# A change to a kernel

A Trainium2 kernel in raw Bass. Each change is traced through the code before it is run; then its result is given, and at the end why.

## The inputs

From the reference program:

~~~python
D_MODEL = 1024
BATCH = 1
SEQ = 256
DEPTH = 2
DEC_BATCH = 8
DEC_SEQ = 8
PAST_LEN = 1024
PAGE_SIZE = 128
HEAD_DIM = 64
ATTN_W = D_MODEL // 2
N_Q_HEADS = ATTN_W // HEAD_DIM
N_KV_HEADS = N_Q_HEADS // 4
Q_GROUP = N_Q_HEADS // N_KV_HEADS
KV_W = N_KV_HEADS * HEAD_DIM
WINDOW = 128
BLOCK = 128
ROT_DIM = HEAD_DIM // 4
ROPE_THETA = 500000.0
SSM_W = D_MODEL - ATTN_W
SSM_GROUP_CH = 16
N_SSM_GROUPS = SSM_W // SSM_GROUP_CH
SSM_STATE = 64
DT_MIN = 1e-3
DT_MAX = 1e-1
MIX_W = ATTN_W + SSM_W
IN_W = ATTN_W + 2 * KV_W + ATTN_W + 2 * SSM_W
SPLIT_IDX = (ATTN_W, ATTN_W + KV_W, ATTN_W + 2 * KV_W, 2 * ATTN_W + 2 * KV_W,
             2 * ATTN_W + 2 * KV_W + SSM_W)
EPS = 1e-6
NEG_INF = -1e30
kernel_name = "hymba_swa_sink_s5_adaln_step"
~~~

The reference program's inputs, by name, type and shape:

~~~text
x_prompt: float32 [1, 256, 1024]
x_sample: float32 [8, 8, 1024]
cache_k: float32 [2, 8, 128, 2, 64]
cache_v: float32 [2, 8, 128, 2, 64]
state_ssm_re: float32 [2, 8, 32, 64]
state_ssm_im: float32 [2, 8, 32, 64]
c_prompt: float32 [1, 1024]
c_sample: float32 [8, 1024]
norm_g: float32 [2, 1024]
w_ada: float32 [2, 1024, 3072]
b_ada: float32 [2, 3072]
w_in: float32 [2, 1024, 2304]
attn_sinks: float32 [2, 8]
ssm_a_re: float32 [2, 32, 64]
ssm_a_im: float32 [2, 32, 64]
ssm_log_dt: float32 [2, 32]
ssm_b_re: float32 [2, 32, 64, 16]
ssm_b_im: float32 [2, 32, 64, 16]
ssm_c_re: float32 [2, 32, 16, 64]
ssm_c_im: float32 [2, 32, 16, 64]
ssm_d: float32 [2, 32, 16]
w_glu: float32 [2, 512, 512]
b_glu: float32 [2, 512]
w_out: float32 [2, 1024, 1024]
final_g: float32 [1024]
~~~

## The kernel

This version passes the check below. Parts that the changes do not touch are left out, as marked.

~~~python
from contextlib import ExitStack
import numpy as np
import concourse.bass as bass
from concourse import mybir
from concourse.alu_op_type import AluOpType as ALU
F32 = mybir.dt.float32
F32R = mybir.dt.float32r
ACT = mybir.ActivationFunctionType
AX = mybir.AxisListType
P = 128
D = 1024
KT = D // P
DEPTH = 2
SEQ = 256
NB = 8
T = 8
NS = NB * T
TOK = SEQ + NS
J = TOK // T
JP = SEQ // T
PAD = 16
NPAIR = 2 * J + PAD
HD = 64
NQ = 4
KV = 2
WIN = 128
COL_K, COL_V, COL_ZA, COL_U, COL_ZS = 512, 640, 768, 1280, 1792
NI = 16
GC = 16
NST = 64
G = 2 * NI
MT = 4
# ... lines 33 to 35 left out
CT = 1 + NB
# ... lines 37 to 53 left out
AROW = 32
# ... lines 55 to 58 left out
QUADS = ((("q1", 1, 0), ("za0", 1, 1), ("za2", 0, 4), ("zs0", 1, 2), ("zs3", 0, 5), ("out3", 1, 3)),
         (("za2", 1, 4), ("zs3", 1, 5)))
QUAD_LOADS = ({"q1": 0, "za2": 1, "zs0": 2, "zs3": 3, "glu1": 4, "out5": 5}, {"za0": 0, "glu1": 1})
# ... lines 62 to 68 stand in the diff
def chunk_units(x):
    return [f"ss{4 * x + n}" if x < 4 else f"gate{4 * x - 16 + n}" for n in range(4)]
# ... lines 71 to 80 left out
LAST_PROJ_JOBS = ["yT4", "yT5"]
LAST_JOBS = ["yT0", "yT1", "yT2", "rmsF", "yT3"]
# ... lines 83 to 89 stand in the diff
def work_jobs():
# ... lines 91 to 101 stand in the diff
        jobs += [(l, x) for x in (("kcT0", "kcT1", "rope3", "rope4", "vT", "K0") if l == 0 else
                                  ("kcT0", "kcT1", "K0", "rope3", "rope4", "vT"))]
        if ahead:
            jobs.append((l + 1, "at1"))
        jobs += [(l, x) for x in ("ktok", "sc00", "sc01", *[f"y{n}" for n in range(4)],
                                  "sc10", "sc11", "sc12", "sc13", "ss0", "ss1", "at4", "state")]
        if ahead:
            jobs.append((l + 1, "at2"))
        jobs += [(l, x) for x in ("PT0", "PT1", "PT2", "PT3", "at5", "PT4", "PT5", "PTc", "PTn", "pv0", "pv1", "pvs")]
        if ahead:
            jobs.append((l + 1, "at3"))
    return jobs + [(DEPTH, job) for job in LAST_JOBS]
# ... lines 114 to 141 left out
class Ring:
# ... lines 143 to 149 left out
    def bank(self, l, job):
        return self.banks[self._at(l, job)[0]]
# ... lines 152 to 154 left out
    def ready(self, l, job):
        b, k = self._at(l, job)
        return self._filled[b], k + 1
    def taken(self, l, job):
        b, k = self._at(l, job)
        return self._emptied[b], k + 1
    def filled(self, l, job):
        return self._filled[self._at(l, job)[0]]
    def emptied(self, l, job):
        return self._emptied[self._at(l, job)[0]]
class Steps:
    def __init__(self, eng, sem):
        self.eng, self.sem, self.n = eng, sem, 0
    def add(self, ins):
        self.n += 1
        ins.then_inc(self.sem, 1)
    def wait(self):
        self.eng.wait_ge(self.sem, self.n)
# ... lines 173 to 197 left out
def build(nc, a, out):
    ctx = ExitStack()
    with ctx:
        def sb(name, shape, dt=F32):
            return ctx.enter_context(nc.sbuf_tensor(name, shape, dt))
        def sem(name):
            return ctx.enter_context(nc.semaphore(name))
# ... lines 205 to 238 left out
        WB = R2[:, :].rearrange("p (n r i q) -> p n r i q", n=4, r=2, i=4)
# ... lines 240 to 244 left out
        h0 = R3[:, 1024:1024 + 2 * P].rearrange("p (r q) -> p r q", r=2)
# ... lines 246 to 268 left out
        stage = hn[:, :, :].rearrange("p a b -> p (a b)")[:, 0:4 * P].rearrange("p (n q) -> p n q", n=4)
        ga = sb("ga", [P, MT, TOK])
        gs = sb("gs", [P, MT, TOK])
# ... lines 272 to 278 left out
        epsb = sb("epsb", [P, 1])
        warm = sb("warm", [P, 1])
        sm = sb("sm", [P, 3, 5, 8])
# ... lines 282 to 334 left out
        kv_stored, state_stored, cache_copied, y_stored = (sem(n) for n in
                                                            ("kv_stored", "state_stored", "cache_copied", "y_stored"))
# ... lines 337 to 339 left out
        work = Ring(banks[3:8], [sem(f"work_filled{b}") for b in range(5)],
                    [sem(f"work_emptied{b}") for b in range(5)], work_jobs())
        def normed_at(l, k):
            return (norm_done, l * (KT - 1) + k + 1) if k < KT - 1 else work.taken(l, "rb")
# ... lines 344 to 349 stand in the diff
        ssm_exp = sem("ssm_exp")
        ssm_val = sem("ssm_val")
# ... lines 352 to 363 left out
        max_ready, p_exp, p_ready = sem("max_ready"), sem("p_exp"), sem("p_ready")
# ... lines 365 to 371 left out
        def _(sp):
# ... lines 373 to 375 left out
            def load(l, unit):
# ... lines 377 to 384 left out
                elif kind in ("q", "za"):
                    for kv in reversed(range(KV)):
                        c0 = (0 if kind == "q" else COL_ZA) + kv * NQ * HD + m * HD
                        src = a["w_in"][l, :, c0:c0 + HD].rearrange("(k p) c -> p k c", p=P)
# ... lines 389 to 393 left out
                elif kind == "glu":
                    src = a["w_glu"][l, :, m * 2 * P:(m + 1) * 2 * P].rearrange("(k p) c -> p k c", p=P)
                    sp.dma_start(dst.rearrange("p (k c) -> p k c", k=MT), src).then_inc(landed, 16)
                else:
                    for kv in range(KV):
                        r0 = kv * NQ * HD
                        src = a["w_out"][l, r0:r0 + NQ * HD, m * P:(m + 1) * P].rearrange("(k p) c -> p k c", p=HD)
                        sp.dma_start(tiles[kv * HD:(kv + 1) * HD, 0:MT, :], src).then_inc(landed, 16)
                    src = a["w_out"][l, MT * P:, m * P:(m + 1) * P].rearrange("(k p) c -> p k c", p=P)
                    sp.dma_start(tiles[:, MT:KT, :], src).then_inc(landed, 16)
            def caches(l):
# ... lines 405 to 408 left out
                for r, name in enumerate(("state_ssm_re", "state_ssm_im")):
                    src = a[name][own].rearrange("o b (i h) p -> (o b i) (h p)", h=2)
# ... lines 411 to 415 left out
            def skew(l, s):
                if s == 0:
                    sp.wait_ge(zeros_set, 4)
                    sp.wait_ge(*work.taken(l, "K0"))
# ... lines 420 to 438 left out
            def y_turns(l):
                for n in range(4):
                    sp.wait_ge(*work.taken(l, f"y{n}"))
# ... lines 442 to 444 left out
                sp.wait_ge(y_out, (l + 1) * 128)
                sp.wait_ge(skew_in, (l + 1) * 2 * T * 16)
# ... lines 447 to 452 stand in the diff
                    .then_inc(vcache_in, 16)
            sp.dma_start(crow[0:1, :], a["c_prompt"]).then_inc(cond_in, 16)
# ... lines 455 to 488 left out
            for own, unit in UNITS[14:]:
# ... lines 490 to 498 left out
                if unit in QUAD_LOADS[l]:
                    load_quad(l, QUAD_LOADS[l][unit])
# ... lines 501 to 512 stand in the diff
                return nc.tensor.matmul(out_, lhsT, rhs, start=start, stop=stop, skip_group_check=free)
            pe.wait_ge(const_in, 16)
# ... lines 515 to 535 left out
            def turn_inputs_B():
                pe.wait_ge(b_in, 16 * 2)
                for n in range(2):
                    b = proj.bank(0, f"BT{n}")
                    for c in range(8):
                        src = Braw[:, n * 8 + c:2048:GC]
# ... lines 542 to 572 left out
                    ins = mm(work.bank(l, "rb")[:, tile * P:tile * P + rows],
                             rstd[0:rows, 0, tile:tile + 1].to_broadcast([rows, P]), ident[0:rows, 0:rows], True, True)
                ins.then_inc(work.filled(l, "rb"), 1)
            def modulation(l, unit):
# ... lines 577 to 581 left out
                src = place(l, unit)
# ... lines 583 to 617 left out
            def project_two(l, jobs, tiles, together):
                for job, k in [(job, k) for k in tiles for job in jobs] if together else \
                        [(job, k) for job in jobs for k in tiles]:
                    if k == 0:
                        pe.wait_ge(used_of(l, job), uses_at(l, job))
                        pe.wait_ge(*proj.room(l, job))
                    if together or job == jobs[0]:
                        pe.wait_ge(h_ready, l * KT + k + 1)
                    o, cols = proj.bank(l, job)[:, 0:TOK], slice(k * P, (k + 1) * P)
                    ins = hi_passes(o, job, k, cols, k, k == 0)
                    if k == KT - 1:
                        ins.then_inc(hi_used, 1)
                    ins = lo_pass(o, job, k, cols, k, k == KT - 1)
                    if k == KT - 1:
                        ins.then_inc(proj.filled(l, job), 1)
            def rope(l, n):
# ... lines 634 to 637 left out
                pe.wait_ge(*proj.taken(l, f"q{n}" if n < 4 else "k"))
                mm(work.bank(l, job)[:, 0:TOK], rot, qraw[:, n % 2, :], True, True).then_inc(work.filled(l, job), 1)
            def turn_B(l, n):
                job, r, q = f"WB{n}", n % 2, n // 2
                pe.wait_ge(*work.room(l, job))
                pe.wait_ge(wb_ready, l * 8 + n + 1)
                b = work.bank(l, job)
                for i in range(4):
                    ins = nc.tensor.transpose(b[:, i * P:(i + 1) * P], WB[:, q, r, i, :], ident)
                ins.then_inc(work.filled(l, job), 1)
            def values(l):
                pe.wait_ge(*proj.taken(l, "v"))
# ... lines 650 to 654 left out
            for l in range(DEPTH):
                if l == 0:
                    pe.wait_ge(*work.taken(0, "cT"))
                    for m in range(4):
                        modulation(0, f"ss{m}")
                    sum_squares(0, "rms", 1)
# ... lines 661 to 664 left out
                            turn_modulation(0, 0)
                    turn_inputs_B()
# ... lines 667 to 685 stand in the diff
                    turn_B(l, n)
                for m in range(2, 4):
                    project(l, f"u{m}")
                for n in TURNED_AFTER[l].get("u3", ()):
                    turn_B(l, n)
                for m in range(4):
# ... lines 692 to 695 left out
                    for n in TURNED_AFTER[l].get(f"q{m}", ()):
                        turn_B(l, n)
                    if m == 2:
                        pe.wait_ge(h0_in, l * 32 + 32)
                        pe.wait_ge(*work.room(l, "h0"))
                        for r in range(2):
                            ins = nc.tensor.transpose(work.bank(l, "h0")[:, r * P:(r + 1) * P], h0[:, r, :], ident)
                        ins.then_inc(work.filled(l, "h0"), 1)
# ... lines 704 to 706 left out
                for n in range(8):
                    job, r, q = f"S{n}", n % 2, n // 2
                    pe.wait_ge(*work.room(l, job))
                    pe.wait_ge(*work.taken(l, f"WB{n}"))
# ... lines 711 to 721 left out
                def kernels():
                    pe.wait_ge(g_ready, l + 1)
                    pe.wait_ge(blocks_set, 2)
                    pe.wait_ge(*work.room(l, "K0"))
                    for n in range(4):
                        for r in range(2):
                            for q in range(4):
                                i = 4 * q + n
                                ins = mm(work.bank(l, "K0")[q * 2 * GC:(q + 1) * 2 * GC, n * P:(n + 1) * P],
                                         Bblk[:, r, i].rearrange("p h c -> p (h c)"),
                                         Gm[:, r, i, 0:T].rearrange("p t c -> p (t c)"), r == 0, r == 1, True)
                    ins.then_inc(work.filled(l, "K0"), 1)
                if l:
                    kernels()
                project(l, "k")
                rope(l, 3)
# ... lines 738 to 747 stand in the diff
                pe.wait_ge(*work.room(l, "ktok"))
                pe.wait_ge(*work.taken(l, "rope4"))
# ... lines 750 to 755 left out
                for kv in range(KV):
                    rows = slice(kv * HD, (kv + 1) * HD)
# ... lines 758 to 831 left out
                def turn_probabilities(tiles):
                    for n in tiles:
# ... lines 834 to 836 left out
                        for i in range(NQ):
                            src = P0[:, kv, i, :] if n < 2 else P1[:, kv, i, (n // 2 - 1) * P:(n // 2) * P]
# ... lines 839 to 941 left out
        def _(act):
# ... lines 943 to 957 left out
            def inputs_B():
                for n in range(2):
                    act.wait_ge(*proj.ready(0, f"BT{n}"))
                    src = proj.bank(0, f"BT{n}")[:, :].rearrange("p (c w) -> p w c", c=8)
# ... lines 962 to 968 left out
            def inputs_C():
                for n in range(4):
                    l, r = n // 2, n % 2
                    act.wait_ge(*work.ready(0, f"CT{n}"))
                    for h in range(2):
                        rows = slice(h * NST, (h + 1) * NST)
                        src = work.bank(0, f"CT{n}")[rows, :].rearrange("p (i h c) -> p i h c", h=2, c=GC)[:, :, h, :]
# ... lines 976 to 980 left out
                step.wait()
# ... lines 982 to 987 left out
            fn(zz[:, 3, :], rowsT[:, P + 2 * W:P + 3 * W], ACT.Exp).then_inc(ssm_val, 1)
            act.wait_ge(ssm_exp, 2)
            fn(zz[:, 6, :], zz[:, 4, :], ACT.Exp).then_inc(ssm_val, 1)
            def hi_part(l, n):
                unit = DENSE[n]
                act.wait_ge(loaded_of(l, unit), loads_at(l, unit))
                if n >= HL or l:
                    act.wait_ge(hi_used, l * len(DENSE) + n - HL + 1)
                fn(w_hi[:, n % HL, :], place(l, unit), ACT.Copy).then_inc(hi_done, 1)
            def root(l, job):
                act.wait_ge(*work.ready(l, job))
                fn(rstd[:, 0, 0:3], work.bank(l, job)[:, 0:3], ACT.Sqrt, bias=epsb[:, 0:1]).then_inc(rstd_raw, 1)
            act.wait_ge(mean_set, 3)
            def modulation_rows(l, x):
                unit = f"ss{4 * x + 3}" if x < 4 else f"gate{4 * x - 13}"
                act.wait_ge(used_of(l, unit), uses_at(l, unit))
                n = AM_JOBS.index((l, f"am{x}"))
                if n:
                    before, job = AM_JOBS[n - 1]
                    act.wait_ge(*work.ready(before, f"at{job[2:]}"))
                fn(arow_of(l, x), ada.bank(l, f"am{x}")[:, :], ACT.Copy).then_inc(ada.emptied(l, f"am{x}"), 1)
            def fetch_table():
                step.add(fn(warm[:, 0:1], epsb[:, 0:1], ACT.Sqrt))
# ... lines 1011 to 1016 stand in the diff
                    ssm_sines()
                    modulation_rows(0, 1)
# ... lines 1019 to 1036 stand in the diff
                        if k >= 2:
                            act.wait_ge(h_ready, l * KT + k - 1)
                        fn(hf[:, k % 2, 0:SEQ], xn(k)[:, 0:SEQ], ACT.Identity,
                           scale=mod[:, KT + k, 0:1], bias=mod[:, k, 0:1]).then_inc(hp_done, 1)
                    for k in (pair, pair + 1):
                        act.wait_ge(hs_done, l * KT + k + 1)
                        act.wait_ge(hp_done, l * KT + k + 1)
                        fn(h_hi[:, k, :], hf[:, k % 2, :], ACT.Copy).then_inc(hhi_done, 1)
                for m in range(4):
                    act.wait_ge(*proj.ready(l, f"u{m}"))
                    fn(u_sb[:, m], proj.bank(l, f"u{m}")[:, 0:TOK].rearrange("p (j t) -> p t j", t=T), ACT.Copy)\
                        .then_inc(proj.emptied(l, f"u{m}"), 1)
                    hi_part(l, m + 2)
                    act.wait_ge(*proj.taken(l, f"u{m}"))
                    act.dma_start(u_dram[m * 8:(m + 1) * 8].rearrange("g c t j -> (g c) (t j)"),
                                  u_sb[:, m].rearrange("p t j -> p (t j)")).then_inc(u_out, 16)
                    if (l, m) == (0, 1):
# ... lines 1054 to 1056 left out
                        for h in range(2):
                            rows = slice(h * NST, (h + 1) * NST)
                            fn(Bblk[rows, :, :, h, :], Bbar[rows], ACT.Copy).then_inc(blocks_set, 1)
                    for n in TURNED_AFTER[l].get(f"u{m}", ()):
                        turned_B(n)
                def raw_rows(n, job):
                    act.wait_ge(*proj.ready(l, job))
                    if n >= 2:
                        act.wait_ge(*work.taken(l, f"rope{n - 2}"))
                    fn(qraw[:, n % 2, :], proj.bank(l, job)[:, 0:TOK], ACT.Copy).then_inc(proj.emptied(l, job), 1)
# ... lines 1067 to 1078 left out
                for n in range(8):
                    job, r, q = f"S{n}", n % 2, n // 2
                    act.wait_ge(*work.ready(l, job))
                    for h in range(2):
                        rows = slice(h * NST, (h + 1) * NST)
                        src = work.bank(l, job)[rows, 0:4 * NPAIR].rearrange(
# ... lines 1085 to 1090 left out
                for n in range(2):
                    act.wait_ge(*work.ready(l, f"kcT{n}"))
                    fn(kcT[:, 4 * n:4 * n + 4, :], work.bank(l, f"kcT{n}")[:, :].rearrange("p (b w) -> p b w", b=4),
                       ACT.Copy).then_inc(work.emptied(l, f"kcT{n}"), 1)
                def kernel_rows():
                        act.wait_ge(*work.ready(l, "K0"))
                        for q in range(4):
                            ins = fn(Ksb[0:2 * GC, 4 * q:4 * q + 4, :],
                                     work.bank(l, "K0")[q * 2 * GC:(q + 1) * 2 * GC, :].rearrange("p (n x) -> p n x", n=4),
                                     ACT.Copy)
                            if q == 3:
                                ins.then_inc(work.emptied(l, "K0"), 1)
                            else:
                                step.add(ins)
                        step.wait()
# ... lines 1106 to 1108 left out
                hi_part(l, 10)
                raw_rows(5, "v")
                hi_part(l, 11)
                act.wait_ge(*work.ready(l, "vT"))
                step.add(fn(vtok[:, 0:2, :], work.bank(l, "vT")[:, 0:2 * P].rearrange("p (n q) -> p n q", n=2), ACT.Copy))
                fn(vtok[0:NS, 2, :], work.bank(l, "vT")[0:NS, 2 * P:3 * P], ACT.Copy).then_inc(work.emptied(l, "vT"), 1)
                def gate(n, job):
                    act.wait_ge(*proj.ready(l, job))
                    if n >= 2:
                        before = f"za{n - 2}" if n - 2 < 4 else f"zs{n - 6}"
# ... lines 1119 to 1131 stand in the diff
                step.wait()
                act.wait_ge(*work.taken(l, "ktok"))
                for prompt, sample, src, new in ((out[2], out[6], ktok, 1), (out[3], out[7], vtok, 2)):
                    act.dma_start(prompt[own].rearrange("o b w v d -> (o b w) (v d)"), src[:, new - 1, :])\
                        .then_inc(kv_stored, 16)
                    act.dma_start(sample[own, :, WIN - T:WIN].rearrange("o b t v d -> (o b) t (v d)"),
                                  src[0:NS, new, :]).then_inc(kv_stored, 16)
                for m in range(2, 4):
                    gate(m, f"za{m}")
# ... lines 1141 to 1155 stand in the diff
                    act.wait_ge(*work.ready(l, f"y{n}"))
                    src = work.bank(l, f"y{n}")[:, 0:4 * NPAIR].rearrange("p (q x) -> p q x", q=4)[:, :, 0:2 * J]
                    fn(Ysb[:, 8 * n:8 * n + 8, :].rearrange("p (q h) j -> p q (h j)", h=2), src, ACT.Copy).then_inc(work.emptied(l, f"y{n}"), 1)
                def gelu_square(m):
                    act.wait_ge(y1_ready, l * MT + m + 1)
                    if m >= 2:
                        act.wait_ge(yg_ready, l * MT + m - 1)
                    fn(ge[:, m % 2, :], ycp[:, m, :], ACT.Square).then_inc(y_sq, 1)
                def gelu_tanh(m):
                    act.wait_ge(y_arg, l * MT + m + 1)
                    fn(ge[:, m % 2, :], ge[:, m % 2, :], ACT.Tanh, scale=GELU_A * GELU_B).then_inc(y_tanh, 1)
                def gelu_hi(m):
                    act.wait_ge(yg_ready, l * MT + m + 1)
                    fn(h_hi[:, MT + m, :], yg[:, m, :], ACT.Copy, scale=0.5).then_inc(yghi, 1)
                def turned_probabilities(n):
                    act.wait_ge(*work.ready(l, f"PT{n}"))
                    fn(PT[:, n // 2, n % 2, :], work.bank(l, f"PT{n}")[:, :], ACT.Copy)\
                        .then_inc(work.emptied(l, f"PT{n}"), 1)
                for n in range(4):
                    act.wait_ge(*work.taken(l, f"y{n}"))
                for t in range(0, T, 2):
                    act.dma_start(y_dram[:, :, t, :].rearrange("g c j -> c g j"), Ysb[t * GC:(t + 1) * GC])\
# ... lines 1178 to 1212 stand in the diff
                act.wait_ge(state_stored, (l + 1) * 64)
                modulation_rows(l, 5)
                hi_part(l, 19)
                for n in range(4):
                    turned_probabilities(n)
                for pair in ((0, 1), (2, 3)):
                    for m in pair:
                        act.wait_ge(*proj.ready(l, f"glu{m}"))
                        if m < 2:
                            act.wait_ge(*proj.taken(l, f"zs{2 + m}"))
                        else:
                            act.wait_ge(gated, l * MT + m - 1)
                        fn(ez[:, m % 2, :], proj.bank(l, f"glu{m}")[:, 0:TOK], ACT.Tanh, scale=0.5,
                           bias=hbglu[:, l, m:m + 1]).then_inc(proj.emptied(l, f"glu{m}"), 1)
# ... lines 1227 to 1231 left out
                fn(PTc, work.bank(l, "PTc")[:, :].rearrange("p (v b q) -> p v b q", v=KV, b=2), ACT.Copy)\
                    .then_inc(work.emptied(l, "PTc"), 1)
                act.wait_ge(*work.ready(l, "PTn"))
                fn(PTn[0:NS], work.bank(l, "PTn")[0:NS, :].rearrange("p (v b q) -> p v b q", v=KV, b=2), ACT.Copy)\
                    .then_inc(work.emptied(l, "PTn"), 1)
                for m in range(MT):
                    act.wait_ge(gated, l * MT + m + 1)
                    fn(h_hi[:, MT + m, :], gs[:, m, :], ACT.Copy, scale=0.125).then_inc(mixhi, 1)
                hi_part(l, 21)
                for job, toks in (("pv0", slice(0, P)), ("pv1", slice(P, SEQ)), ("pvs", slice(SEQ, TOK))):
                    act.wait_ge(*work.taken(l, job))
# ... lines 1243 to 1279 left out
        def _(dve):
# ... lines 1281 to 1348 left out
            def lo_part(l, n):
                unit = DENSE[n]
                dve.wait_ge(hi_done, l * len(DENSE) + n + 1)
                if n >= HL or l:
                    before, old = (l, DENSE[n - HL]) if n >= HL else (l - 1, DENSE[n - HL])
                    if old.startswith("glu"):
                        dve.wait_ge(*proj.ready(before, f"glu{2 * int(old[3:]) + 1}"))
                    else:
                        dve.wait_ge(*proj.ready(before, old))
                tt(w_lo[:, n % HL, :], place(l, unit), w_hi[:, n % HL, :].bitcast(F32), ALU.subtract)\
                    .then_inc(used_of(l, unit), 1)
# ... lines 1360 to 1363 left out
            def modulation_of(l, x):
                c = (ADA_SS + ADA_GATE)[x]
                dst = mod[:, 4 * c:4 * c + 4, :]
                dve.wait_ge(*work.ready(l, f"at{x}"))
                src = work.bank(l, f"at{x}")[:, :].rearrange("p (q j c) -> p q c j", j=4, c=AROW)[:, :, 0:CT, :]
                v.tensor_reduce(dst, src, AX.X, ALU.add).then_inc(work.emptied(l, f"at{x}"), 1)
                dve.wait_ge(*work.taken(l, f"at{x}"))
                bias = small[:, l, S_BADA + 4 * c:S_BADA + 4 * c + 4].unsqueeze(2).to_broadcast([P, 4, CT])
                if c in (2, 3):
                    own(tt(dst, dst, bias, ALU.add))
                    g = small[:, l, S_G + 4 * (c - 2):S_G + 4 * (c - 1)].unsqueeze(2).to_broadcast([P, 4, CT])
                    stt(dst, dst, 1.0, g, ALU.add, ALU.mult).then_inc(mod_ready, 1)
                else:
                    tt(dst, dst, bias, ALU.add).then_inc(mod_ready, 1)
# ... lines 1378 to 1453 left out
            def carriers(q):
                i0, shape = 4 * q, [P, 4, T + 1, GC]
                t = scan[:, :, :].rearrange("p n x -> p (n x)")[:, 0:4 * (T + 1) * GC].rearrange(
                    "p (i s c) -> p i s c", i=4, s=T + 1)
                t2 = pt[:, :, :].rearrange("p n x -> p (n x)")[:, 0:4 * (T + 1) * GC].rearrange(
                    "p (i s c) -> p i s c", i=4, s=T + 1)
                re, im = (Gm[:, r, i0:i0 + 4] for r in range(2))
                def A(ap):
                    return ap[:, i0:i0 + 4, :].unsqueeze(3).to_broadcast(shape)
                def C(ap):
                    return ap[:, i0:i0 + 4, :].unsqueeze(2).to_broadcast(shape)
                step.add(tt(im, A(Asd[:, 1]), C(Csb[:, 0, 0]), ALU.mult))
                step.add(tt(t, A(Apow[:, 0, 1]), C(Csb[:, 0, 1]), ALU.mult))
                own(tt(t2, A(Apow[:, 0, 0]), C(Cdif), ALU.mult))
                own(tt(re, im, t, ALU.add))
                if q < 3:
                    own(tt(im, im, t2, ALU.add))
                else:
                    tt(im, im, t2, ALU.add).then_inc(g_ready, 1)
                    dve.wait_ge(g_ready, 1)
            step.wait()
            own(ts(hbglu[:, :, :], small[:, :, S_BGLU:S_BGLU + MT], 0.5, None, ALU.mult))
            for l in range(DEPTH):
# ... lines 1477 to 1494 left out
                for pair in range(0, KT, 2):
# ... lines 1496 to 1502 left out
                    dve.wait_ge(mod_ready, (2 if pair < 4 else 4) if l == 0 else l * 6 + 4)
# ... lines 1504 to 1508 left out
                    step.wait()
# ... lines 1510 to 1516 left out
                if l == 0:
                    inputs_scaled()
                    for m in range(4):
                        lo_part(0, m + 2)
                        turned_inputs(m)
                    dve.wait_ge(sinks_turned, 1)
                    dve.wait_ge(sinks_in, 48)
                    cp(small[:, :, S_SINKS:S_SINKS + KV],
# ... lines 1525 to 1530 stand in the diff
                        lo_part(l, m + 2)
                def rope(n):
                    job = f"rope{n}"
                    if n:
                        dve.wait_ge(*work.taken(l, f"rope{n - 1}"))
                    dve.wait_ge(*proj.taken(l, f"q{n}" if n < 4 else "k"))
# ... lines 1537 to 1539 left out
                    if n < 4:
                        step.add(tt(qT[:, n, :], rt[:, 0, 0:SEQ], rt[:, 1, 0:SEQ], ALU.add))
                        tt(qs[:, :, n, :], samples(rt[:, 0, :]), samples(rt[:, 1, :]), ALU.add)\
                            .then_inc(work.emptied(l, job), 1)
                    else:
                        tt(kT[:, :], rt[:, 0, :], rt[:, 1, :], ALU.add).then_inc(work.emptied(l, job), 1)
                lo_part(l, 6)
                for m in range(3):
                    if m < 2:
                        lo_part(l, 7 + m)
                    else:
                        dve.wait_ge(*work.ready(l, "h0"))
# ... lines 1552 to 1564 stand in the diff
                dve.wait_ge(*work.taken(l, "h0"))
                dve.wait_ge(*work.taken(l, "S7"))
                step.wait()
# ... lines 1568 to 1579 left out
                def silu(n, job, dst):
                    dve.wait_ge(gate_tanh, l * 8 + n + 1)
                    stt(dst, ez[:, n % 2, :], 1.0, proj.bank(l, job)[:, 0:TOK], ALU.add, ALU.mult).then_inc(proj.emptied(l, job), 1)
# ... lines 1583 to 1588 left out
                for k in range(1, JP // 2):
# ... lines 1590 to 1593 left out
                    step.wait()
                    own(tt(rec[:, 0], rec[:, 0], wide[:, :, :, k], ALU.add))
                    own(tt(fin[:, :, 0, :] if last else Hst[:, :, :, 2 * k + 2], rec[:, 0], rec[:, 1], ALU.add))
                    if k == 3:
                        lo_part(l, 11)
                        rope(4)
                    if k in GATES_AT:
# ... lines 1601 to 1606 stand in the diff
                own(tt(Hst[:, :, :, 1:JP:2], Hst[:, :, :, 1:JP:2], prod, ALU.add))
                for h in range(2):
                    rows = slice(h * NST, (h + 1) * NST)
# ... lines 1610 to 1612 left out
                step.add(tt(part[0], Hst[:, :, :, JP:J], b8, ALU.mult))
                own(tt(part[1], Hst[:, ::-1, :, JP:J], b8i, ALU.mult))
# ... lines 1615 to 1622 stand in the diff
                def masked(job, dst, mask, n):
                    dve.wait_ge(*work.ready(l, job))
                    src = work.bank(l, job)[:, 0:n * dst.shape[2]].rearrange("p (i k) -> p i k", i=n)
                    tt(dst, src, mask, ALU.add).then_inc(work.emptied(l, job), 1)
                def maximum(g):
                    buf, n = ((P0, NQ), (P1, NQ), (Ps, 2))[g]
                    job = ("sc01", "sc13", "ss1")[g]
                    dve.wait_ge(*work.taken(l, job))
                    x = KV * n
                    sink = (cur[:, S_SINKP:S_SINKP + 8] if g < 2
                            else cur[:, S_SINKS:S_SINKS + KV].unsqueeze(2).to_broadcast([P, KV, 2]))
# ... lines 1634 to 1639 left out
                def normalize(g):
                    buf, n = ((P0, NQ), (P1, NQ), (Ps, 2))[g]
                    x = KV * n
                    dve.wait_ge(p_exp, l * 3 + g + 1)
                    own(tt(sm[:, g, 2, 0:x], sm[:, g, 2, 0:x], sm[:, g, 3, 0:x], ALU.add))
                    own(v.reciprocal(sm[:, g, 4, 0:x], sm[:, g, 2, 0:x]))
                    r = sm[:, g, 4, 0:x].rearrange("p (v i) -> p v i", v=KV).unsqueeze(3)\
                        .to_broadcast([P, KV, n, buf.shape[3]])
                    tt(buf, buf, r, ALU.mult).then_inc(p_ready, 1)
# ... lines 1649 to 1664 left out
                def gelu_product(m):
                    dve.wait_ge(y_tanh, l * MT + m + 1)
                    stt(yg[:, m, :], ge[:, m % 2, :], 1.0, ycp[:, m, :], ALU.add, ALU.mult).then_inc(yg_ready, 1)
                def gelu_lo(m):
# ... lines 1669 to 1685 stand in the diff
                gelu_product(0)
# ... lines 1687 to 1705 stand in the diff
                        dve.wait_ge(*proj.taken(l, f"glu{m}"))
                        own(stt(e, e, 1.0, yg[:, m, :], ALU.add, ALU.mult))
                        dst = gs[:, m, :].rearrange("p (j t) -> p t j", t=T)
# ... lines 1709 to 1714 stand in the diff
                        .then_inc(mix_ready, 1)
                heads = (("pv0", slice(0, P)), ("pv1", slice(P, SEQ)), ("pvs", slice(SEQ, TOK)))
                for job, toks in heads:
                    dve.wait_ge(*work.ready(l, job))
                    if job != "pvs":
                        tt(ga[:, :, toks], work.bank(l, job)[:, :].rearrange("p (i q) -> p i q", i=NQ), ga[:, :, toks],
                           ALU.mult).then_inc(work.emptied(l, job), 1)
                    else:
                        g4 = ga[:, :, toks].rearrange("p i (b t) -> p i b t", b=NB)
                        tt(g4, work.bank(l, job)[:, 0:NS * NQ].rearrange("p (b i t) -> p i b t", b=NB, i=NQ), g4,
                           ALU.mult).then_inc(work.emptied(l, job), 1)
                lo_part(l, 21)
                for n, (job, toks) in enumerate(heads):
                    dve.wait_ge(*work.taken(l, job))
# ... lines 1729 to 1732 left out
                for m in range(8):
# ... lines 1734 to 1740 left out
                    tt(rt[:, 0, 0:NS].rearrange("p (b t) -> p b t", b=NB), samples(b[:, 0:TOK]),
                       per_sample(2 * KT + m), ALU.mult).then_inc(proj.emptied(l, job), 1)
                    dve.wait_ge(*proj.taken(l, job))
# ... lines 1744 to 1869 left out
~~~

## The check

Each version is built for the chip and then run in the instruction-level simulator with its race detector on. The run must end, and the outputs must be finite and agree with the reference within bounds. A version can fail by a data race, a semaphore race, a deadlock, NaN or inf, wrong values, a read of memory that it has not written, or a refusal by the build. The simulator fills memory that was never written with NaN and refuses most reads of bytes that still belong to an earlier tile.

## Change 1, to the kernel above

~~~diff
--- before.py
+++ after.py
@@ -62,7 +62,7 @@
 EARLY = (["ss0", "ss1", "u0", "u1"], ["u2", "u3", "u0", "u1"])
 EARLY_AT = "out3"
 CACHES_AT = "q1"
-SKEW_AT = (["zs1"] * T,
+SKEW_AT = (["zs0"] * T,
            ["za1", "za1", "za2", "za2", "za3", "za3", "zs0", "zs0"])
 GATES_AT = (8, 12)
 HL = 2
@@ -83,7 +83,7 @@
 AM_JOBS = [(0, f"am{x}") for x in range(4)] + [(own, f"am{x}") for own, x in CHUNKS]
 ADA_JOBS = AM_JOBS[:4] + [(0, "sinks")] + AM_JOBS[4:]
 TURNED_AFTER = ({"u3": (0, 1, 2, 3), "q0": (4, 5), "q1": (6,), "q2": (7,)},
-                {"rms": (0, 1, 2, 3), "u1": (4, 5), "q1": (6,), "q2": (7,)})
+                {"out7": (0, 1), "rms": (2, 3), "rb": (4, 5), "u1": (6, 7)})
 def proj_jobs():
     return ([(0, "BT0"), (0, "BT1")] + [(l, job) for l in range(DEPTH) for job in PROJ_LAYER]
             + [(DEPTH, job) for job in LAST_PROJ_JOBS])
@@ -91,11 +91,14 @@
     jobs = [(0, "cT")] + [(0, f"xT{k}") for k in range(4)] + [(0, "rowsT")] + [(0, f"xT{k}") for k in range(4, KT)]
     for l in range(DEPTH):
         ahead = l + 1 < DEPTH
-        jobs += [(l, "rms"), (l, "rb")]
         if l == 0:
+            jobs += [(l, "rms"), (l, "rb")]
             jobs += [(0, f"at{x}") for x in range(4)] + [(0, f"CT{n}") for n in range(4)]
-        jobs += [(l, x) for x in ("WB0", "WB1", "WB2", "WB3", "WB4", "WB5", "rope0", "WB6", "rope1", "WB7", "h0",
-                                  "rope2")]
+            jobs += [(l, x) for x in ("WB0", "WB1", "WB2", "WB3", "WB4", "WB5", "rope0", "WB6", "rope1", "WB7", "h0",
+                                      "rope2")]
+        else:
+            jobs += [(l, x) for x in ("WB0", "WB1", "rms", "WB2", "WB3", "rb", "WB4", "WB5", "WB6", "WB7", "rope0",
+                                      "rope1", "h0", "rope2")]
         if ahead:
             jobs.append((l + 1, "at0"))
         jobs += [(l, f"S{n}") for n in range(8)]
@@ -344,6 +347,7 @@
         def output_ring(n):
             return proj if f"yT{n}" in LAST_PROJ_JOBS else work
         dve_step, act_step, pool_step = sem("dve_step"), sem("act_step"), sem("pool_step")
+        staged = sem("staged")
         silu_c, silu_r = sem("silu_c"), sem("silu_r")
         sinks_in = sem("sinks_in")
         ldt_wide = sem("ldt_wide")
@@ -447,6 +451,15 @@
                 for m in range(MT):
                     sp.dma_start(ycp[:, m, :], y_dram[m * 8:(m + 1) * 8].rearrange("g c t j -> (g c) (t j)"))\
                         .then_inc(y_back, 16)
+            def states(l):
+                own = slice(l, l + 1)
+                sp.wait_ge(staged, l + 1)
+                sp.wait_ge(*work.taken(l, "state"))
+                for r in range(2):
+                    sp.dma_start(out[8 + r][own].rearrange("o b (i h) p -> (o b i) (h p)", h=2), stage[:, r, :])\
+                        .then_inc(state_stored, 16)
+                    sp.dma_start(out[4 + r][own].rearrange("o b (i h) p -> (o b i) (h p)", h=2), stage[0:NI, 2 + r, :])\
+                        .then_inc(state_stored, 16)
             def cached_values(l):
                 sp.wait_ge(*work.ready(l, "y3"))
                 sp.dma_start(vc, a["cache_v"][l:l + 1].rearrange("o b w v d -> w (o b) (v d)"))\
@@ -501,12 +514,14 @@
                 if unit == "zs3":
                     y_turns(l)
                     cached_values(l)
+                    states(l)
                 if unit == CACHES_AT:
                     caches(l)
                 for s in range(T):
                     if SKEW_AT[l][s] == unit:
                         skew(l, s)
             sp.wait_ge(cache_copied, DEPTH * 32)
+            sp.wait_ge(state_stored, DEPTH * 64)
         @block.tensor
         def _(pe):
             def mm(out_, lhsT, rhs, start, stop, free=False):
@@ -667,19 +682,24 @@
                     turn_modulation(0, 1)
                     for m in range(8, 12):
                         modulation(0, f"ss{m}")
-                    project_two(0, ("u0", "u1"), range(4), True)
                     for m in range(12, 16):
                         modulation(0, f"ss{m}")
                         if m == 13:
                             turn_modulation(0, 2)
+                    project_two(0, ("u0", "u1"), range(2), True)
                     turn_modulation(0, 3)
+                    project_two(0, ("u0", "u1"), range(2, 4), True)
                     project_two(0, ("u0", "u1"), range(4, KT), False)
                     turn_inputs_C()
                     turn_sinks()
                 else:
+                    for n in TURNED_AFTER[l]["out7"]:
+                        turn_B(l, n)
                     sum_squares(l, "rms", l + 1)
+                    for n in TURNED_AFTER[l]["rms"]:
+                        turn_B(l, n)
                     spread_root(l)
-                    for n in TURNED_AFTER[l]["rms"]:
+                    for n in TURNED_AFTER[l]["rb"]:
                         turn_B(l, n)
                     project_two(l, ("u0", "u1"), range(KT), True)
                 for n in TURNED_AFTER[l].get("u1", ()):
@@ -738,10 +758,10 @@
                 project(l, "v")
                 rope(l, 4)
                 values(l)
+                if l == 0:
+                    kernels()
                 project(l, "za0")
                 modulations(l, "za0")
-                if l == 0:
-                    kernels()
                 project(l, "za1")
                 if l + 1 < DEPTH:
                     turn_modulation(l + 1, 1)
@@ -1011,6 +1031,13 @@
             fetch_table()
             for l in range(DEPTH):
                 step.restart()
+                def turned_B(n):
+                    act.wait_ge(*work.ready(l, f"WB{n}"))
+                    src = work.bank(l, f"WB{n}")[:, :].rearrange("p (i q) -> p i q", i=4)
+                    fn(WB[:, n // 2, n % 2], src, ACT.Copy)\
+                        .then_inc(work.emptied(l, f"WB{n}"), 1)
+                for n in TURNED_AFTER[l].get("out7", ()):
+                    turned_B(n)
                 root(l, "rms")
                 if l == 0:
                     modulation_rows(0, 0)
@@ -1019,18 +1046,12 @@
                     inputs_B()
                     hi_part(0, 0)
                     hi_part(0, 1)
-                def turned_B(n):
-                    act.wait_ge(*work.ready(l, f"WB{n}"))
-                    src = work.bank(l, f"WB{n}")[:, :].rearrange("p (i q) -> p i q", i=4)
-                    fn(WB[:, n // 2, n % 2], src, ACT.Copy)\
-                        .then_inc(work.emptied(l, f"WB{n}"), 1)
+                    modulation_rows(0, 2)
                 for pair in range(0, KT, 2):
                     if l == 0 and pair == 4:
-                        modulation_rows(0, 2)
                         modulation_rows(0, 3)
-                    if pair < 6:
-                        for n in TURNED_AFTER[l].get("rms", ())[pair:pair + 2]:
-                            turned_B(n)
+                    for n in TURNED_AFTER[l].get({0: "rms", 2: "rb"}.get(pair), ()):
+                        turned_B(n)
                     act.wait_ge(mod_ready, (2 if pair < 4 else 4) if l == 0 else l * 6 + 4)
                     for k in (pair, pair + 1):
                         act.wait_ge(*normed_at(l, k))
@@ -1119,13 +1140,13 @@
                         act.wait_ge(*proj.taken(l, before))
                     fn(ez[:, n % 2, :], proj.bank(l, job)[:, 0:TOK], ACT.Tanh, scale=0.5).then_inc(gate_tanh, 1)
                 own = slice(l, l + 1)
+                if l == 0:
+                    kernel_rows()
                 for m in range(2):
                     gate(m, f"za{m}")
                     if m == 0 and l + 1 < DEPTH:
                         modulation_rows(l + 1, 1)
                     hi_part(l, 12 + m)
-                    if (l, m) == (0, 0):
-                        kernel_rows()
                 act.wait_ge(*work.ready(l, "ktok"))
                 step.add(fn(ktok[:, 0, :], work.bank(l, "ktok")[:, 0:P], ACT.Copy))
                 fn(ktok[0:NS, 1, :], work.bank(l, "ktok")[0:NS, P:2 * P], ACT.Copy).then_inc(work.emptied(l, "ktok"), 1)
@@ -1141,15 +1162,16 @@
                     hi_part(l, 12 + m)
                     if m == 2:
                         modulation_rows(l, 4)
-                def exponentials(g):
+                def exponentials(g, heads=range(KV)):
                     buf, n = ((P0, NQ), (P1, NQ), (Ps, 2))[g]
                     act.wait_ge(max_ready, l * 3 + g + 1)
-                    for v in range(KV):
+                    for v in heads:
                         for i in range(n):
                             x = v * n + i
                             fn(buf[:, v, i, :], buf[:, v, i, :], ACT.Exp, scale=SCALE, bias=sm[:, g, 1, x:x + 1],
                                accum_out=sm[:, g, 2, x:x + 1])
-                    fn(sm[:, g, 3, 0:KV * n], sm[:, g, 3, 0:KV * n], ACT.Exp).then_inc(p_exp, 1)
+                    if KV - 1 in heads:
+                        fn(sm[:, g, 3, 0:KV * n], sm[:, g, 3, 0:KV * n], ACT.Exp).then_inc(p_exp, 1)
                 exponentials(0)
                 act.wait_ge(fin_ready, l + 1)
                 for n in range(4):
@@ -1178,35 +1200,30 @@
                         .then_inc(y_out, 16)
                 act.wait_ge(*work.ready(l, "at4"))
                 act.wait_ge(*work.ready(l, "state"))
-                step.add(fn(stage[:, 0:2, :], work.bank(l, "state")[:, 0:2 * P].rearrange("p (r q) -> p r q", r=2), ACT.Copy))
+                fn(stage[:, 0:2, :], work.bank(l, "state")[:, 0:2 * P].rearrange("p (r q) -> p r q", r=2), ACT.Copy)\
+                    .then_inc(staged, 1)
                 fn(stage[0:NI, 2:4, :], work.bank(l, "state")[0:NI, 2 * P:4 * P].rearrange("p (r q) -> p r q", r=2),
                    ACT.Copy).then_inc(work.emptied(l, "state"), 1)
-                step.wait()
-                act.wait_ge(*work.taken(l, "state"))
-                for r in range(2):
-                    act.dma_start(out[8 + r][own].rearrange("o b (i h) p -> (o b i) (h p)", h=2), stage[:, r, :])\
-                        .then_inc(state_stored, 16)
-                    act.dma_start(out[4 + r][own].rearrange("o b (i h) p -> (o b i) (h p)", h=2), stage[0:NI, 2 + r, :])\
-                        .then_inc(state_stored, 16)
-                exponentials(1)
                 gate(4, "zs0")
                 hi_part(l, 16)
+                gelu_square(0)
+                gelu_square(1)
+                exponentials(1, (0,))
+                gelu_tanh(0)
+                gelu_tanh(1)
+                gate(5, "zs1")
+                hi_part(l, 17)
                 if l + 1 < DEPTH:
                     act.wait_ge(state_stored, (l + 1) * 64)
                     modulation_rows(l + 1, 2)
-                gelu_square(0)
-                gelu_square(1)
-                exponentials(2)
-                gate(5, "zs1")
-                hi_part(l, 17)
-                gelu_tanh(0)
-                gelu_tanh(1)
                 gelu_square(2)
                 gelu_square(3)
+                exponentials(1, (1,))
+                gelu_tanh(2)
+                gelu_tanh(3)
                 gate(6, "zs2")
                 hi_part(l, 18)
-                gelu_tanh(2)
-                gelu_tanh(3)
+                exponentials(2)
                 gate(7, "zs3")
                 for m in range(MT):
                     gelu_hi(m)
@@ -1525,6 +1542,7 @@
                        ada.bank(0, "sinks")[:, 0:DEPTH * KV].rearrange("p (l s) -> p l s", l=DEPTH))\
                         .then_inc(ada.emptied(0, "sinks"), 1)
                     outputs_summed()
+                    carriers(0)
                     dve.wait_ge(rest_in, 16)
                 else:
                     for m in range(4):
@@ -1552,13 +1570,12 @@
                         cp(Hst[:, :, :, JP:J], work.bank(l, "h0")[:, 0:2 * P].rearrange(
                             "p (r b i) -> p r i b", r=2, b=NB)).then_inc(work.emptied(l, "h0"), 1)
                     rope(m)
-                    if l == 0:
-                        carriers(m)
                 lo_part(l, 9)
                 if l + 1 < DEPTH:
                     modulation_of(l + 1, 0)
                 if l == 0:
-                    carriers(3)
+                    for q in range(1, 4):
+                        carriers(q)
                 step.add(v.memset(Hst[:, :, :, 0:1], 0.0))
                 for h in range(2):
                     step.add(v.memset(Hblk[h * NST:(h + 1) * NST, :, :, 1 - h, :], 0.0))
@@ -1601,6 +1618,8 @@
                         n = GATES_AT.index(k)
                         silu(n, f"za{n}", ga[:, n, :])
                         lo_part(l, 12 + n)
+                        if n == 1 and l + 1 < DEPTH:
+                            modulation_of(l + 1, 1)
                 step.add(tt(Hst[:, :, :, 1:JP:2], Hst[:, :, :, 0:JP:2], a8, ALU.mult))
                 own(tt(prod, Hst[:, ::-1, :, 0:JP:2], a8i, ALU.mult))
                 own(tt(Hst[:, :, :, 1:JP:2], Hst[:, :, :, 1:JP:2], even, ALU.add))
@@ -1615,8 +1634,6 @@
                 own(tt(part[0], part[0], Ssb[:, :, :, JP:J], ALU.add))
                 tt(fin[:, :, 1:1 + NB, :].rearrange("p r b i -> p r i b"), part[0], part[1], ALU.add)\
                     .then_inc(fin_ready, 1)
-                if l + 1 < DEPTH:
-                    modulation_of(l + 1, 1)
                 for n in (2, 3):
                     silu(n, f"za{n}", ga[:, n, :])
                     lo_part(l, 12 + n)
@@ -1669,17 +1686,17 @@
                     dve.wait_ge(yghi, l * MT + m + 1)
                     stt(h_lo[:, MT + m, :], yg[:, m, :], 0.5, h_hi[:, MT + m, :].bitcast(F32), ALU.mult,
                         ALU.subtract).then_inc(yglo, 1)
-                silu(4, "zs0", gs[:, 0, :])
-                lo_part(l, 16)
-                modulation_of(l, 4)
                 dve.wait_ge(y_back, (l + 1) * 64)
                 dve.wait_ge(kv_stored, (l + 1) * 64)
                 for m in range(MT):
                     stt(ycp[:, m, :], u_sb[:, m].rearrange("p t j -> p (t j)"), cur[:, S_D + m:S_D + m + 1],
                         ycp[:, m, :], ALU.mult, ALU.add).then_inc(y1_ready, 1)
+                silu(4, "zs0", gs[:, 0, :])
+                lo_part(l, 16)
                 dve.wait_ge(y1_ready, (l + 1) * MT)
                 gelu_argument(0)
                 gelu_argument(1)
+                modulation_of(l, 4)
                 normalize(0)
                 silu(5, "zs1", gs[:, 1, :])
                 lo_part(l, 17)
@@ -1687,19 +1704,18 @@
                 gelu_product(1)
                 gelu_argument(2)
                 gelu_argument(3)
-                normalize(1)
                 silu(6, "zs2", gs[:, 2, :])
                 lo_part(l, 18)
+                gelu_product(2)
+                gelu_product(3)
                 if l + 1 < DEPTH:
                     modulation_of(l + 1, 2)
-                gelu_product(2)
-                gelu_product(3)
+                normalize(1)
                 silu(7, "zs3", gs[:, 3, :])
                 for m in range(MT):
                     gelu_lo(m)
                 lo_part(l, 19)
                 normalize(2)
-                modulation_of(l, 5)
                 for pair in ((0, 1), (2, 3)):
                     for m in pair:
                         e = ez[:, m % 2, :]
@@ -1709,6 +1725,7 @@
                         tt(dst, dst, e.rearrange("p (t j) -> p t j", t=T), ALU.mult).then_inc(gated, 1)
                     if pair[0] == 0:
                         lo_part(l, 20)
+                        modulation_of(l, 5)
                 for m in range(MT):
                     dve.wait_ge(mixhi, l * 7 + 1 + m)
                     stt(h_lo[:, MT + m, :], gs[:, m, :], 0.125, h_hi[:, MT + m, :].bitcast(F32), ALU.mult, ALU.subtract)\
~~~

### Trace

1. Diff in order:
- SKEW_AT[0] moves from zs1 to zs0.
- TURNED_AFTER[1] becomes out7/rms/rb/u1, and the `work` ring order for l=1 is changed to match.
- New semaphore `staged`.
- SP gains `states(l)`, run at zs3, and an end wait on `state_stored`.
- PE, l=0: ss12..15 come before u0/u1, and `project_two` is split into 2, 2 and 4 tiles. PE, l=1: B turns are spread out. `kernels()` for l=0 comes before za0.
- ACT: `turned_B` at out7; `modulation_rows(0,2)` earlier; `kernel_rows` before za0; `exponentials` split by head; the state DMAs removed; gelu, gates and exponentials reordered.
- DVE: `carriers(0)` early and 1..3 together; `modulation_of` of (l+1,1), (l,4), (l+1,2) and (l,5) moved; the ycp block before zs0; normalize(1) later.

2. Ring order for l=1. PE emits WB0, WB1, rms, WB2, WB3, rb, WB4, WB5, then u0/u1, then WB6, WB7. The job list is the same. The old order put WB6 between rope0 and rope1 with q1:(6), and WB7 before h0 with q2:(7). So rope(m-1) precedes the turns of q{m}, and the new tail rope0, rope1, h0, rope2 agrees. Relative banks are WB0 0, WB1 1, rms 2, WB2 3, WB3 4, rb 0, WB4 1, WB5 2, WB6 3, WB7 4. rb needs WB0 emptied, and ACT does that before `root`. WB4 needs WB1, also before root. WB6 needs WB2, emptied in ACT's pair 0. No cycle. ACT takes WB in the same order: 0,1 at out7; 2,3 in pair 0; 4,5 in pair 2; 6,7 after u1.

3. Does `turn_B(1,0)` wait for something that itself needs rms? It waits `wb_ready` at 1*8+0+1 = 9. The writer of `wb_ready` is left out. Four of these turns already stood before `spread_root`, so they did not need rb; dependence on rms cannot be shown from the printed lines.

4. PE start, l=0. m=12 needs the ada bank of am2 if the ring is tight. ACT runs `modulation_rows(0,2)` before pair 0; it waits for the use of ss11 and for at1 ready, both issued by PE earlier (`turn_modulation(0,1)` and m 8..11). Then PE's turn of at2 at m=13 finds its rows. `turn_modulation(0,3)` follows tiles 0,1; ACT reaches rows 3 at pair 4, after pairs 0 and 2. Those need `mod_ready` 2, `norm_done` and `h_ready`, none of which comes from the later PE tiles. Rows 3 wait for at2 ready, which is issued. Tiles 0..7 are still covered once, with start at k=0 and filled at k=7.

5. K0. PE order is rope4, vT, K0, and the ring for l=0 is rope3, rope4, vT, K0, at1, so it matches. K0 needs `g_ready` 1, from `carriers(3)`, which stands before the scan on DVE, and `blocks_set` 2 from ACT's u1 turn. ACT reaches `kernel_rows` after copying vT, before gate za0, matching PE. Room for K0 is the bank of kcT0, emptied by ACT. SP blocks at zs0 for K0, after loading zs0. Before K0, ACT needs only `hi_part` 10 and 11 (za0, za1), which are loaded earlier.

6. `carriers(0)` now follows `outputs_summed()` directly. It reads Csb, Cdif, Apow and Asd, and writes Gm and the scan and pt scratch. Is Cdif complete? The Trainium skill's VectorE page warns that DRAIN does not make a same-engine read-after-write safe. The body of `outputs_summed` is left out, so whether it ends in a wait is open. Between the q's, each carrier ends with `own`, so reuse of t and t2 in carriers 1..3 is ordered, and q=3 waits `g_ready`.

7. `stage` aliases `hn`. The first copy increments `staged`, the second empties state. SP waits `staged` l+1 and `work.taken(l,"state")`, so both ACT writes are complete before the four DMAs. These give 64 per layer. ACT still waits `state_stored` (l+1)*64 before `modulation_rows(l+1,2)` and before `modulation_rows(l,5)`. `gelu_square(0)` now precedes that wait, but in l=1 the old code also ran it without one, so `ge` cannot overlap `stage`. The wait on at4 ready before staging is kept.

8. Could DVE block on y_back before `lo_part(l,16)` while SP needs that part? DENSE runs u 0-3, q 4-7, k 8, v 9, za 10-13, zs 14-17, so part 16 is zs2. SP must load zs3 before `y_turns`. That load would need the slot of zs2 only with a single slot, which is unlikely here. `lo_part` 15 stands earlier on DVE. ACT gives `hi_part` 16 before `gelu_square(0)`.

9. ACT/DVE interleave. ACT: gate4, hi16, sq0, sq1, exp(1,head 0), tanh0, tanh1, gate5, hi17, rows, sq2, sq3, exp(1,head 1), tanh2, tanh3, gate6, hi18, exp2, gate7. DVE: y1, silu4, lo16, arg0, arg1, at4, norm0, silu5, lo17, prod0, prod1, arg2, arg3, silu6, lo18, prod2, prod3, at2, norm1, silu7. sq2 needs `yg_ready` 1, sq3 needs 2: products 0 and 1 precede, needing only tanh0/1. arg2 needs sq2. tanh2 needs arg2. gate6 needs zs0 taken, by silu4; gate7 needs zs1, by silu5. No cycle between the two.

10. `exponentials(1,(0,))` does not signal. The head 1 call ends with the sink exponential and `p_exp`, so the count stays l*3+2; ACT is strict FIFO by the PSUM page. normalize(1) comes after it.

11. Rows (l+1,2) now follow gate5, so PE must project zs1 before turning at2. PE's line is left out; the printed analogue turns at1 after za1, one projection after its quad at za0, which fits. PE's turns of PT2 and PT3 against zs2 are also hidden.

12. `modulation_of` order of `mod_ready` stays (1,0),(1,1),(0,4),(1,2),(0,5),(1,3). At k=12, at1 needs PE's turn after za1, and ACT rows 1 after gate0: both are free of later DVE work. at5 is emptied after glu0/1; its bank goes next to pv0, five jobs later (PT4, PT5, PTc, PTn, pv0). ACT copies PTc only after all the glu tanh, and pv0 likely already follows glu on PE. No cycle.

13. No certain fault is found. Residual risks are hidden PE positions (deadlock) and the tail of `outputs_summed` (race). The riskiest new access is SP's read of `stage`; `sp.wait_ge(staged, l + 1)` with `work.taken(l, "state")` closes it. The forecast is a pass.

Verdict before the run: it passes the check (chance of passing: 72 in 100).

### Result

The version passed the check. It also gave the right result on a Trainium2 chip.

## Why change 1 passed

A near version deadlocked:

~~~text
DeadlockException: Deadlock detected!
simulate(): machine quiescent with 30 timeline(s) still parked — deadlock:
  core 0 I-1627: parked on SemWait { wait: SyncWait { sync_type: semaphore, id: 165, ant_name: Some("work_emptied2"), wait_mode: sem_ge_imm, wait_value: Some(13), wait_reg: None }, receive_overhead_ns: 29 }
  core 0 I-256: parked on SemWait { wait: SyncWait { sync_type: semaphore, id: 208, ant_name: Some("gated"), wait_mode: sem_ge_imm, wait_value: Some(4), wait_reg: None }, receive_overhead_ns: 0 }
[cut]
~~~

From that version to this one:

~~~diff
--- before.py
+++ after.py
@@ -454,5 +454,6 @@
             def states(l):
                 own = slice(l, l + 1)
-                sp.wait_ge(staged, (l + 1) * 2)
+                sp.wait_ge(staged, l + 1)
+                sp.wait_ge(*work.taken(l, "state"))
                 for r in range(2):
                     sp.dma_start(out[8 + r][own].rearrange("o b (i h) p -> (o b i) (h p)", h=2), stage[:, r, :])\
@@ -1203,7 +1204,5 @@
                     .then_inc(staged, 1)
                 fn(stage[0:NI, 2:4, :], work.bank(l, "state")[0:NI, 2 * P:4 * P].rearrange("p (r q) -> p r q", r=2),
-                   ACT.Copy).then_inc(staged, 1)
-                act.wait_ge(staged, (l + 1) * 2)
-                step.add(fn(warm[:, 0:1], epsb[:, 0:1], ACT.Copy))
+                   ACT.Copy).then_inc(work.emptied(l, "state"), 1)
                 gate(4, "zs0")
                 hi_part(l, 16)
~~~

The riskiest part is the handover of `state` from ACT to SP. The second copy into `stage` ends in `.then_inc(work.emptied(l, "state"), 1)`. That increment tells SP the copy is complete and gives the PSUM bank back to PE. SP waits for `staged` at `l + 1` and for `work.taken(l, "state")`, so both copies precede the four DMAs.

The near version kept the data order, through `staged` at `(l + 1) * 2`, but the second copy incremented `staged` and nothing emptied the bank. `work_jobs()` puts layer 0's `state` at index 62, counting from 0. With jobs dealt in turn over five banks (the `Ring` body is left out), that is bank 2, whose thirteenth release is due from `state`. The next job there is index 67, `PT3`, which needs 13 releases. The message shows exactly `work_emptied2` with `wait_value: Some(13)`, likely PE before `PT3`. The wait on `gated` for 4 is likely downstream; the message names no engine.

The deciding rule comes from the code: every ring job must increment its own emptied semaphore once.

The trace in hindsight. The forecast was right. Step 7 holds: both `stage` copies finish before SP's DMAs. It noted that the second copy "empties state" but did not follow that release to `PT3`, the use the near version lost. Step 3 is false: "Four of these turns already stood before `spread_root`". In the old code none did; all four followed it, and the change moves four ahead. That left `wb_ready` at 9 without support, and the run settles it. Step 8 rested on a guessed `DENSE` and slot count, steps 11 and 12 on unseen PE positions. The pass settles these deadlock doubts, and the race detector found no fault at step 6's open end of `outputs_summed`.

To carry over. When a semaphore that orders a copy is swapped for another, list everything the old increment released. A ring bank also needs its emptied count, so find the next job on that bank and the value it waits for.
